# A change to a kernel

A Trainium2 kernel in raw Bass. Each change is traced through the code before it is run; then its result is given, and at the end why.

## The inputs

From the reference program:

~~~python
D_MODEL = 1024
BATCH = 1
SEQ = 1024
DEPTH = 1
HEAD_DIM = 64
N_SWA_HEADS = 8
N_SWA_KV = 2
WINDOW = 128
BLOCK = 128
N_DSA_HEADS = 4
N_IDX_HEADS = 4
IDX_DIM = 64
TOPK_MAX = 256
N_MEM_HEADS = 4
MEM_LEN = 256
N_BRANCH = 3
D_FF = 4 * D_MODEL
ROPE_THETA = 10000.0
EPS = 1e-6
SWA_WIDTH = N_SWA_HEADS * HEAD_DIM
SWA_KV_WIDTH = N_SWA_KV * HEAD_DIM
DSA_WIDTH = N_DSA_HEADS * HEAD_DIM
MEM_WIDTH = N_MEM_HEADS * HEAD_DIM
IN_SPLITS = (SWA_WIDTH, SWA_KV_WIDTH, SWA_KV_WIDTH,
             DSA_WIDTH, HEAD_DIM, HEAD_DIM,
             N_IDX_HEADS * IDX_DIM, IDX_DIM, N_IDX_HEADS,
             MEM_WIDTH, N_BRANCH * D_MODEL)
D_IN = sum(IN_SPLITS)
D_MIX = D_MODEL
D_MLSTM = D_MIX // 2
D_POOL = D_MIX - D_MLSTM
N_MLSTM_HEADS = 4
HEAD_DIM_2 = D_MLSTM // N_MLSTM_HEADS
POOL_WINDOWS = (2, 4, 8, 16)
N_POOL_GROUPS = len(POOL_WINDOWS)
POOL_GROUP_DIM = D_POOL // N_POOL_GROUPS
N_DIRS = 2
N_GATE_COLS = N_DIRS * 2 * N_MLSTM_HEADS
D_FF_2 = 4 * D_MODEL
CHUNK = 128
def setup_inputs(seed=0):
    out = dict(first_inputs(seed))
    for name, value in second_inputs(seed + 1).items():
        if name != "x":
            out[name + "_2"] = value
    return out
def setup_inputs(seed=0):
    import zlib
    import numpy as np
    out = dict(_drawn_inputs(seed))
    spreads = {}
    factors = {'g_mix': 5.251,
     'b_gate': 8.0,
     'sinks': 33.816,
     'g_mem': 8.0,
     'g_mlp': 2.777,
     'b_igate_2': 41.58,
     'g_head_2': 5.01}
    for name, (base, spread) in spreads.items():
        noise = np.random.default_rng([zlib.crc32(name.encode()), seed]).standard_normal(out[name].shape)
        drawn = base * np.exp(spread * noise) if base else spread * noise
        out[name] = __import__('jax').numpy.asarray(drawn.astype(out[name].dtype))
    for name, factor in factors.items():
        out[name] = (out[name] * factor).astype(out[name].dtype)
    return out
~~~

## The kernel

This version passes the check below. Parts that the changes do not touch are left out, as marked.

~~~python
import numpy as np
import concourse.bass as bass
from concourse import mybir
from contextlib import ExitStack
def build(nc, a, out):
    f32, f32r, i32 = mybir.dt.float32, mybir.dt.float32r, mybir.dt.int32
    ALU = mybir.AluOpType
    ACT = mybir.ActivationFunctionType
    AX = mybir.AxisListType
    ds = bass.ds
    P = 128
    S, D = 1024, 1024
    NT, KT = S // P, D // P
    HALF = 512
# ... lines 15 to 19 left out
    FC = 8
# ... lines 21 to 30 left out
    x1_d = nc.dram_tensor("x1_scratch", (P, NT, D), f32).ap()
    mod_d = nc.dram_tensor("mod_scratch", (24, 256), f32).ap()
    rows_d = nc.dram_tensor("rows_scratch", (2, 8, S), f32).ap()
    so_d = nc.dram_tensor("sig_o_scratch", (512, S), f32).ap()
    yh_d = nc.dram_tensor("yb_hi_scratch", (512, S), f32).ap()
    yl_d = nc.dram_tensor("yb_lo_scratch", (512, S), f32).ap()
    ctx = ExitStack()
    with ctx:
        BASE = (nc.sbuf_base + 31) // 32 * 32
        def at(name, shape, dt, offset):
            return nc.alloc_sbuf_tensor_at(name, shape, dt, offset=BASE + offset)
# ... lines 42 to 48 left out
        SLOT = 32768
        s0, s1, s2, s3 = [SLOT0 + i * SLOT for i in range(4)]
        MISC = SLOT0 + 4 * SLOT
# ... lines 52 to 54 left out
        mcur = [MISC]
# ... lines 56 to 88 left out
        hss = misc("hss", [P, 3, 32])
        nd = misc("nd", [P, 2, 4])
        smask = misc("smask", [P, 256])
        rowv = misc("rowv", [P, D])
        c_gmix, c_gmem, c_bgate, c_gmlp, c_gmix2, c_gffn2, c_ghead, c_pool, c_c = \
# ... lines 94 to 134 left out
        ptd = [at("dsa_probsT0", [P, 8, P], f32, s3), at("dsa_probsT1", [P, 8, P], f32, mcur[0] - 4096)]
        oT = [act_pair("oT0", s0), act_pair("oT1", s1)]
# ... lines 137 to 144 left out
        xs = at("xs", [P, NT, D], f32, s0)
        xn = at("xn", [P, NT, D], f32, s1)
        junk1 = at("junk1", [P, D], f32, s1 + 28672)
        junk2 = at("junk2", [P, D], f32, s3 + 28672)
        rowf = at("last_gain", [P, D], f32, s3 + 24576)
        h2 = [act_pair("h2_0", s2), act_pair("h2_1", s3)]
        hid = [(at(f"hid{h}_hi", [P, 4, HALF], f32r, s1 + h * 16384),
                at(f"hid{h}_lo", [P, 4, HALF], f32r, s1 + h * 16384 + 8192)) for h in range(2)]
        qhT = at("qhT", [P, 4, S], f32, s0)
        khT = at("khT", [P, 4, S], f32, s0 + 16384)
        vx = at("vx", [P, NT, 4, P + 1], f32, s1)
        PADDED = S + 16
        up = at("up", [P, PADDED], f32, s1 + 16544)
        tp = [at("pool_a", [P, PADDED], f32, s1 + 20704), at("pool_b", [P, PADDED], f32, s1 + 24864)]
        yb = [(at(f"yb{i}_hi", [P, 512], f32r, s1 + 20704 + 4160 * i),
               at(f"yb{i}_lo", [P, 512], f32r, s1 + 22752 + 4160 * i)) for i in range(2)]
        wp = at("wp", [P, 4, P], f32, s1 + 29536)
# ... lines 162 to 167 stand in the diff
        rrev = at("row_cm_rev", [8, S], f32, s2 + 24576)
        rtmp = at("row_tmp", [8, S], f32, s2 + 28672)
        hsum = [at("hsum0", [P, 4, 512], f32, s2 + 8192), at("hsum1", [P, 4, 512], f32, s3 + 8192)]
        Cx = at("Cx", [P, 2, 4, P + 1], f32, s1 + 16544)
        vw = at("vw", [P, 2, 4, P + 1], f32, s1 + 20704)
        Nx = at("Nx", [P, 2, 4, P + 1], f32, s1 + 24864)
        kn = [at(f"kn{c}", [P, 512], f32, (s2 if c < 4 else s3 + 16384) + 2048 * (c % 4)) for c in range(8)]
        Ew = at("Ew", [P, 2, 512], f32, s3 + 24576)
        ROWV = mcur[0] - 4096
# ... lines 177 to 179 left out
        qc = at("qcols", [P, 3, 8, 8], f32, ROWV + 512)
        bc = at("bcast", [P, 8, 17], f32, ROWV + 1280)
# ... lines 182 to 188 stand in the diff
        def sem(name):
            return ctx.enter_context(nc.semaphore(name))
        w_in = [sem(f"w_in{i}") for i in range(NRAW)]
        w_hi, w_lo = sem("w_hi"), sem("w_lo")
        group_done, group_free = sem("group_done"), sem("group_free")
        vec_in, mem_in, mask_made, ident_made, ifr_made = [sem(n) for n in
            ("vec_in", "mem_in", "mask_made", "ident_made", "ifr_made")]
        x_in = [sem(f"x_in{i}") for i in range(4)]
        n_ss, n_v, n_sq, n_rs, n_xn, n_tr, n_hi, n_lo = [sem("norm_" + n) for n in
            ("sums", "inv", "sqrt", "rstd", "xn", "tr", "hi", "lo")]
        pos_f, cols_tr, cols_ok, tab = sem("pos_f"), sem("cols_tr"), sem("cols_ok"), sem("tab")
        tab_r, tab_s = sem("tab_r"), sem("tab_s")
        r_ab, r_q, r_tr, r_ev, qm_raw = [sem(n) for n in ("rope_ab", "rope_q", "rope_tr", "rope_ev", "qm_raw")]
        kvm_ev = sem("kvm_ev")
        at_sc, at_s, at_mx, at_ex, at_p, at_tr, at_pt, at_pv, at_oh, at_ol = [sem("at_" + n) for n in
            ("sc", "s", "mx", "ex", "p", "tr", "pt", "pv", "oh", "ol")]
        at_od = [sem("at_od0"), sem("at_od1")]
        bg_ok = sem("bg_ok")
        ada_r, ada_t = sem("ada_rows"), sem("ada_tr")
        chain = sem("chain")
        is_sc, is_r, is_s = sem("isc_scores"), sem("isc_relu"), sem("isc_sum")
        g_sig, g_out = sem("gate_sig"), [sem("gate_out0"), sem("gate_out1")]
        d_sc, d_s, d_mx, d_ex, d_p, d_tr, d_pt, d_pv, d_oh, d_ol = [sem("dsa_" + n) for n in
            ("sc", "s", "mx", "ex", "p", "tr", "pt", "pv", "oh", "ol")]
        sel_done = sem("sel_done")
        ada_in, ada_mm, ada_e, ada_c, ada_ok = [sem("ada_in0"), sem("ada_in1")], sem("ada_mm"), sem("ada_e"), sem("ada_c"), sem("ada_ok")
        o_in = sem("o_in")
        row_in, x_gain, x_kept = sem("row_in"), sem("x_gain"), sem("x_kept")
        n_mod = sem("norm_mod")
        so_out = [sem("so_out0"), sem("so_out1")]
        wp_in, p_in, p_mix, p_mm, p_hi, p_lo, p_out = [sem("pool_" + n) for n in
            ("w", "in", "mix", "mm", "hi", "lo", "out")]
        gb_in, c_made, vx_one, l_g2, l_rev, l_tr, l_rows, l_e, l_l, l_mp, l_colt, l_colj, l_col, l_ec, l_ce = [
            sem("lstm_" + n) for n in ("gb", "const", "one", "g2", "rev", "tr", "rows", "e", "l", "mp", "colt", "colj",
                                       "col", "ec", "ce")]
        m_s, m_b, m_e, m_x, m_vw, m_sw, m_p1, m_p2, m_nf, m_h, m_p3, m_c = [sem("rec_" + n) for n in
            ("s", "b", "e", "x", "vw", "sw", "p1", "p2", "nf", "h", "p3", "c")]
# ... lines 226 to 233 stand in the diff
        st_in, st_m, st_s, st_hi, st_lo = [sem("st_in0"), sem("st_in1")], sem("st_m"), sem("st_s"), sem("st_hi"), sem("st_lo")
        xs_in, x_add = [sem("xs_in0"), sem("xs_in1")], sem("x_add")
        f_hi, f_lo, f_r, _ = sem("ff_hi"), sem("ff_lo"), sem("ff_relu"), None
# ... lines 237 to 242 left out
        C_PS, C_PD, C_OUT, C_FF = 11, 12, 13, 15
        GG, GP, GO, GF = 36, 84, 132, 148
        ISC = [(b, h) for b in range(2, NT) for h in range(4)]
        DSA = [(b, h) for b in range(NT) for h in range(4)]
        gstage = [at(f"gstage{i}", [P, 512], f32, mcur[0] - 4096 + 2048 * i) for i in range(2)]
        C_V, C_G, C_O, C_U, C_K, C_QH, C_OUT2, C_FF2 = 31, 32, 33, 34, 35, 36, 37, 39
        GV, GG2, GOO, GU, GQ, GO2, GF2 = 340, 348, 352, 360, 376, 384, 400
        MU = [(s_, d) for s_ in range(8) for d in range(2)]
        C_MEM, C_Q, C_KVQ, C_QM, C_IDX, C_GATE = 0, 1, 2, 3, 4, 5
        WIDTH = {C_QM: 256, C_IDX: 452, C_G: P}
        FIRST = [kpieces(a["w_mem_kv"][0], 0, 512), kpieces(w1, 0, 512), kpieces(w1, 512, 512),
                 kpieces(w1, 1476, 256), kpieces(w1, 1024, 452)]
        UNITS = [("swa", b, g) for b in range(NT) for g in range(2)] + [("mem", b, 0) for b in range(NT)]
# ... lines 256 to 258 left out
        def _(sp):
# ... lines 260 to 265 left out
            for j in range(4):
                sp.dma_start(xin[:, 2 * j:2 * j + 2, :], x_v[:, 2 * j:2 * j + 2, :]).then_inc(x_in[j], 16)
# ... lines 268 to 303 left out
            for n in range(16):
# ... lines 305 to 311 left out
                if n == 8:
                    sp.wait_ge(group_done, GP + 24)
                    for t in range(5):
                        sp.dma_start(xs[:, t, :], x_v[:, t, :]).then_inc(xs_in[0], 16)
# ... lines 316 to 319 left out
            for t in range(5, 8):
                sp.dma_start(xs[:, t, :], x_v[:, t, :]).then_inc(xs_in[1], 16)
            load_chunk(C_OUT + 1, kpieces(a["w_out"][0], 512, 512))
            def load_ff(c0, win, wout):
                with sp.Fori(0, FC) as i:
                    for p in range(8):
                        load_piece(2 * i + c0, p, win[p * P:(p + 1) * P, ds(i * 512, 512)])
                    for p in range(8):
                        load_piece(2 * i + c0 + 1, p, wout[ds(i * 512 + (p // 2) * P, P), (p % 2) * 512:(p % 2 + 1) * 512])
            load_ff(C_FF, a["w_mlp_in"][0], a["w_mlp_out"][0])
            win2 = a["w_in_2"][0]
            load_chunk(C_V, kpieces(win2, 1024, 512))
            for t in range(NT):
                sp.wait_ge(x_gain, t + 1)
                sp.dma_start(x1_d[:, t, :], xs[:, t, :]).then_inc(x_kept, 16)
            load_chunk(C_G, kpieces(win2, 2048, P))
# ... lines 336 to 343 left out
            load_chunk(C_QH, kpieces(win2, 0, 512))
            load_chunk(C_OUT2, kpieces(a["w_out_2"][0], 0, 512))
            sp.wait_ge(group_done, GO2)
# ... lines 347 to 349 left out
            load_chunk(C_OUT2 + 1, kpieces(a["w_out_2"][0], 512, 512))
            sp.wait_ge(m_h, 16)
            sp.wait_ge(p_out, 16 * 16)
# ... lines 353 to 370 stand in the diff
                sp.wait_ge(x_gain, 9 + t)
                sp.dma_start(o_v[:, t, :], xs[:, t, :]).then_inc(out_done, 16)
            sp.wait_ge(out_done, 16 * 8)
        @block.gpsimd
        def _(pool):
# ... lines 376 to 386 left out
            for i in range(32):
                f = float(np.power(np.float32(10000.0), -np.float32(i) / np.float32(32), dtype=np.float32))
                last = nc.gpsimd.memset(ifr[:, i:i + 1], f)
            last.then_inc(ifr_made, 1)
# ... lines 391 to 393 left out
            def rotate(o, h0, n, m, dup):
                for lo, op in ((0, ALU.subtract), (32, ALU.add)):
                    x = A[:, h0:h0 + n, lo:lo + 32]
                    y = B[:, h0:h0 + n, 32 - lo:64 - lo]
# ... lines 398 to 431 left out
            def split_lo(c, par):
                for p in range(8):
                    pool.wait_ge(w_hi, 8 * c + p + 1)
                    nc.gpsimd.tensor_tensor(W[par][1][:, p, :], raw[:, p % NRAW, :], W[par][0][:, p, :].bitcast(f32),
                                            ALU.subtract).then_inc(w_lo, 1)
# ... lines 437 to 442 left out
            pool.dma_start(brows[:, :], a["b_ada_2"][0].rearrange("(n c) -> n c", c=256)).then_inc(b_in, 16)
            pool.wait_ge(ada_r, 1)
            pool.dma_start(mod_d, mrows[:, :]).then_inc(mod_out, 16)
            for n in range(16):
                G = stage[n // 8][n % 2]
                pool.wait_ge(st_m, n + 1)
                nc.gpsimd.tensor_tensor(G[:, 0, :], G[:, 0, :], G[:, 1, :], ALU.add).then_inc(st_s, 1)
                pool.wait_ge(st_s, 2 * n + 1)
                nc.gpsimd.tensor_tensor(G[:, 0, :], G[:, 0, :], G[:, 2, :], ALU.add).then_inc(st_s, 1)
# ... lines 452 to 477 left out
            for g in range(4):
                for h in range(2):
                    pool.wait_ge(p_lo, 2 * g + h + 1)
                    for d, o in ((yh_d, yb[g % 2][0]), (yl_d, yb[g % 2][1])):
                        pool.dma_start(d[g * P:(g + 1) * P, h * HALF:(h + 1) * HALF], o[:, :].bitcast(f32)).then_inc(p_out, 16)
            pool.wait_ge(group_done, GO2)
# ... lines 484 to 493 left out
            for m, (s_, d) in enumerate(MU[:14]):
                if m >= 2:
                    pool.wait_ge(m_p3, m - 1)
                c = 7 * d + s_ * (1 - 2 * d)
                for h in range(4):
                    l = nc.gpsimd.tensor_scalar(vw[:, d, h, :], vx[:, c, h, :], ec[:, 1, s_, 4 * d + h:4 * d + h + 1],
                                                None, ALU.mult)
                l.then_inc(m_vw, 1)
            pool.wait_ge(m_h, 16)
            pool.wait_ge(mod_out, 16)
            row(rowv, mod_row(2))
            pool.wait_ge(x_add, 152)
            row(rowv, mod_row(5))
            pool.wait_ge(group_done, GF2 + 24 * (FC - 1) + 8)
            row(rowf, a["g_final_2"].rearrange("(o n) -> o n", o=1))
        @block.scalar
        def _(act):
            A_ = nc.scalar.activation
            def split_hi(c, par, used):
                for p in range(8):
                    act.wait_ge(w_in[p % NRAW], 16 * (2 * c + p // NRAW + 1))
                    if p == 0 and used is not None:
                        act.wait_ge(group_done, used)
                    n = WIDTH.get(c, 512) if isinstance(c, int) else 512
                    A_(W[par][0][:, p, 0:n], raw[:, p % NRAW, 0:n], ACT.Copy).then_inc(w_hi, 1)
            def norm_sums(src, tiles, base, first, n0):
                for j, t in enumerate(tiles):
                    if n0 + j:
                        act.wait_ge(n_ss, n0 + j)
                    if first(j) is not None:
                        act.wait_ge(*first(j))
                    A_(junk[:, :], src[:, j, :], ACT.Square, accum_out=ss[:, base + j:base + j + 1]).then_inc(n_ss, 1)
            def norm_hi(n0, groups):
                for n, (dst, gain, w) in enumerate(groups):
                    act.wait_ge(n_tr, n0 + n + 1)
                    A_(dst, XB[(n0 + n) % 4][:, 0:w], ACT.Copy, scale=cols[:, gain:gain + 1]).then_inc(n_hi, 1)
            norm_sums(memx, range(2), 8, lambda j: (mem_in, 16) if j == 0 else None, 0)
            norm_sums(xin, range(8), 0, lambda j: (x_in[j // 2], 16) if j % 2 == 0 else None, 2)
# ... lines 532 to 561 left out
            def att_exp(u):
# ... lines 563 to 565 left out
                for i in range(4):
                    A_(pr[:, u % 3, i, 0:nk], pr[:, u % 3, i, 0:nk], ACT.Exp, bias=nm[:, u % 2, i:i + 1],
                       accum_out=rs[:, u % 2, i:i + 1])
# ... lines 569 to 643 left out
            def dsa_exp(u):
# ... lines 645 to 647 left out
                A_(pd[:, u % 3, 0:n], pd[:, u % 3, 0:n], ACT.Exp, bias=nm[:, 0, u % 3:u % 3 + 1],
                   accum_out=rs[:, 0, u % 3:u % 3 + 1]).then_inc(d_ex, 1)
# ... lines 650 to 669 left out
            for n in range(16):
                h, j = n // 8, n % 8
                if n == 15:
                    split_hi(C_OUT, 1, GO)
                act.wait_ge(st_s, 2 * n + 2)
                A_(mT[h][0][:, j, :], stage[h][n % 2][:, 0, :], ACT.Copy).then_inc(st_hi, 1)
            split_hi(C_OUT + 1, 0, GO)
            split_hi(C_FF, 1, GO + 8)
            def stats(j, h, junk, ready):
                for q in range(4):
                    t = 4 * h + q
                    act.wait_ge(*ready(t))
                    act.wait_ge(n_ss, 10 + 4 * j + q)
# ... lines 683 to 692 stand in the diff
                        act.wait_ge(group_done, i * 24 + (g0 + n + 1))
                        A_(x, x, ACT.Relu).then_inc(f_r, 1)
                        act.wait_ge(f_r, 2 * m + 1)
                        A_(x, x, ACT.Square).then_inc(f_r, 1)
                        act.wait_ge(f_r, 2 * m + 2)
# ... lines 698 to 713 stand in the diff
                    x = XB[(n0 + n) % 4][:, :]
                    act.wait_ge(n_tr, n0 + n + 1)
                    A_(x, x, ACT.Identity, scale=amod[:, a0 + k:a0 + k + 1], bias=modc[:, b0 + k:b0 + k + 1])\
                        .then_inc(n_mod, 1)
                    act.wait_ge(n_mod, m0 + n + 1)
                    A_(h2[h][0][:, k, :], x, ACT.Copy).then_inc(n_hi, 1)
            summed = lambda x0: lambda t: (x_add, x0 + 16 * (FC - 1) + 2 * t + 2)
            stats(2, 0, junk2, summed(8))
            stats(3, 0, junk2, lambda t: (x_gain, t + 1))
# ... lines 723 to 732 stand in the diff
            act.wait_ge(x_kept, 16 * 8)
            for n in range(4):
                act.wait_ge(group_done, GG2 + n + 1)
                A_(grow[:, 256 * n:256 * n + 256], bank[n][0:16, 0:256], ACT.Copy).then_inc(group_free, 1)
            split_hi(C_U, 0, GOO)
            for n in range(8):
# ... lines 739 to 744 left out
                act.dma_start(so_d[(n // 2) * P:(n // 2 + 1) * P, (n % 2) * 512:(n % 2 + 1) * 512], ogst[n % 2][:, :])\
# ... lines 746 to 751 left out
            split_hi(C_K, 1, GU)
            act.wait_ge(vx_one, 1)
            for g in range(4):
                for h in range(2):
                    act.wait_ge(group_done, GU + 4 * g + h + 1)
# ... lines 757 to 759 left out
                act.wait_ge(group_free, GU + 4 * g + 2)
# ... lines 761 to 763 left out
                    for b in range(2):
                        act.wait_ge(so_out[b], 16 * 4)
# ... lines 766 to 771 stand in the diff
                for h in range(2):
                    n = 2 * g + h
                    act.wait_ge(p_mm, n + 1)
                    if n:
                        act.wait_ge(p_out, 32 * n)
                    x = XB[n % 2][:, :]
# ... lines 778 to 784 stand in the diff
                A_(qhT[:, n // 2, (n % 2) * 512:(n % 2 + 1) * 512], bank[n % 4][:, :], ACT.Copy, scale=qscale)\
                    .then_inc(group_free, 1)
# ... lines 787 to 789 left out
            split_hi(C_OUT2 + 1, 0, GO2)
            def weights(m):
                s_, d = MU[m]
                act.wait_ge(m_e, m + 1)
                for h in range(4):
# ... lines 795 to 800 stand in the diff
                    weights(m + 1)
                act.wait_ge(m_p1, m + 1)
                if m >= 2:
                    act.wait_ge(m_h, m - 1)
# ... lines 805 to 816 stand in the diff
                A_(yT[n // 4][0][:, n % 4, :], yv[:, n % 2, :], ACT.Copy).then_inc(y_hi, 1)
# ... lines 818 to 826 stand in the diff
        def _(dve):
            tt, tsc, stt = nc.vector.tensor_tensor, nc.vector.tensor_scalar, nc.vector.scalar_tensor_tensor
# ... lines 829 to 833 left out
            def split_lo(c, par):
                for p in range(8):
                    n = WIDTH.get(c, 512) if isinstance(c, int) else 512
                    dve.wait_ge(w_hi, 8 * c + p + 1)
                    tt(W[par][1][:, p, 0:n], raw[:, p % NRAW, 0:n], W[par][0][:, p, 0:n].bitcast(f32),
                       ALU.subtract).then_inc(w_lo, 1)
            def norm_rstd(lo, hi, k):
                v, r, s = rst[:, 2, lo:hi], rst[:, 1, lo:hi], rst[:, 0, lo:hi]
                link(tsc(v, ss[:, lo:hi], 1.0 / D, EPS, ALU.mult, ALU.add))
# ... lines 843 to 846 left out
                link(tsc(r, r, -0.5, 1.5, ALU.mult, ALU.add))
                link(tt(s, s, r, ALU.mult))
            def norm_lo(n0, groups):
                for n, (hi, lo, gain, w) in enumerate(groups):
                    dve.wait_ge(n_hi, n0 + n + 1)
                    stt(lo, XB[(n0 + n) % 4][:, 0:w], cols[:, gain:gain + 1], hi.bitcast(f32), ALU.mult,
                        ALU.subtract).then_inc(n_lo, 1)
# ... lines 854 to 860 left out
            nc.vector.tensor_copy(posT[:, :], XB[0][:, P:P + NT]).then_inc(cols_ok, 1)
# ... lines 862 to 977 left out
            def count_from(bits, op=ALU.is_ge):
                for b in range(2, NT):
                    n = (b + 1) * P
                    count[0] += 1
                    tsc(cmpj[:, 0:n], isc[b][:, :], bits[:, b - 2:b - 1].bitcast(f32), None, op, ALU.add,
                        accum_out=cnt[:, b - 2:b - 1]).then_inc(chain, 1)
# ... lines 984 to 995 left out
            def step(base=None):
                c0 = count[0]
# ... lines 998 to 1019 left out
            def select(b):
                n, s_, t_ = (b + 1) * P, isc[b][:, :], thr[:, b - 2:b - 1].bitcast(f32)
# ... lines 1022 to 1025 left out
                stt(s_, s_, t_, rel[:, 0:n], ALU.is_le, ALU.subtract).then_inc(sel_done, 1)
                dve.wait_ge(sel_done, b - 1)
            def dsa_masked(u):
# ... lines 1029 to 1034 left out
                X = XB[2 * (u % 2)]
# ... lines 1036 to 1069 left out
            dve.wait_ge(b_in, 16)
            tt(mrows[:, :], bank[3][0:NPC, 0:256], brows[:, :], ALU.add).then_inc(ada_r, 1)
# ... lines 1072 to 1074 left out
            for n in range(16):
# ... lines 1076 to 1084 left out
                if n == 15:
                    dve.wait_ge(w_lo, 8 * (C_PD + 1))
                    split_lo(C_OUT, 1)
# ... lines 1088 to 1094 left out
            def half_rows(h):
                for t in range(4 * h, 4 * h + 4):
                    tsc(xn[:, t, :], xs[:, t, :], rst[:, 0, t:t + 1], None, ALU.mult).then_inc(n_xn, 1)
            for c in range(2):
                split_lo(C_OUT + 1 + c, c)
                for t in range(NT):
# ... lines 1101 to 1106 left out
                    x = xs[:, t, 512 * c:512 * c + 512]
                    tt(x, x, bank[g % 4][:, :], ALU.add).then_inc(group_free, 1)
                    if c == 1:
                        dve.wait_ge(group_free, g + 1)
                        dve.sem_inc(x_add, 1)
                        if t == 5:
# ... lines 1113 to 1129 stand in the diff
                        for m in range(2):
                            g = i * 24 + (g0 + 8 + 2 * t + m)
                            x = xs[:, t, 512 * m:512 * m + 512]
                            dve.wait_ge(group_done, g + 1)
                            dve.wait_ge(x_add, i * 16 + (x0 + 2 * t + m))
                            if k:
                                b = bank[(2 * t + m) % 4][:, :]
                                tt(b, b, rowv[:, 512 * m:512 * m + 512], ALU.mult).then_inc(gt_x, 1)
                                dve.wait_ge(gt_x, i * 16 + (17 + 2 * t + m))
                            tt(x, x, bank[(2 * t + m) % 4][:, :], ALU.add).then_inc(x_add, 1)
                            dve.wait_ge(x_add, i * 16 + (x0 + 2 * t + m + 1))
# ... lines 1141 to 1150 stand in the diff
                dve.wait_ge(x_gain, g0 + t + 1)
            def first_half_gained(j, rows, g0, gain):
                def behind(t):
                    if t == 4:
                        half_rstd(j, 0)
                        dve.wait_ge(row_in, 16 * rows)
                        gained(0, g0, gain)
                    elif t == 5:
                        gained(1, g0, gain)
                        gained(2, g0, gain)
# ... lines 1161 to 1167 stand in the diff
                    dve.wait_ge(n_hi, n0 + n + 1)
                    tt(h2[h][1][:, k, :], XB[(n0 + n) % 4][:, :], h2[h][0][:, k, :].bitcast(f32), ALU.subtract)\
                        .then_inc(n_lo, 1)
            for i, (g, sc) in enumerate(((c_gmix2, 8), (c_gffn2, 32))):
                link(tsc(amod[:, 8 * i:8 * i + 8], modc[:, sc:sc + 8], 1.0, None, ALU.add))
                link(tt(amod[:, 8 * i:8 * i + 8], amod[:, 8 * i:8 * i + 8], cols[:, g:g + 8], ALU.mult))
# ... lines 1174 to 1182 stand in the diff
            link(nc.vector.memset(gsel[:, :, :], 0.0))
            for i in range(2):
                for d in range(2):
                    l = nc.vector.tensor_copy(gsel[:, 2 * i + d, 4 * d:4 * d + 4], ident[0:16, 8 * d + 4 * i:8 * d + 4 * i + 4])
            l.then_inc(l_g2, 1)
            for c in (C_G, C_O, C_U):
                split_lo(c, c % 2)
# ... lines 1190 to 1192 left out
            for h in range(2):
                hsl = slice(512 * h, 512 * h + 512)
                tsc(rg[:, hsl], XB[h][0:8, :], gbias[:, 0:1], None, ALU.add)
                l = tsc(rbb[:, hsl], XB[2 + h][0:8, :], gbias[:, 1:2], None, ALU.add)
# ... lines 1197 to 1200 left out
            for s_ in range(8):
                x = rbb[:, s_ * P:(s_ + 1) * P]
                l = nc.vector.tensor_tensor_scan(x, x, zero[0:8, 0:1].broadcast_to([8, P]), 0.0, ALU.add, ALU.add)
# ... lines 1204 to 1206 left out
            for s_ in range(8):
                x, e = rg[:, s_ * P:(s_ + 1) * P], (s_ + 1) * P
# ... lines 1209 to 1223 left out
            link(tt(ec[:, 2, :, :], qc[:, 1, :, :], qc[:, 2, :, :], ALU.add))
            link(tsc(ec[:, 2, :, :], ec[:, 2, :, :], -1.0, None, ALU.mult))
            tt(ec[:, 3, :, :], mp, cl, ALU.subtract).then_inc(l_ce, 1)
            for g in range(4):
# ... lines 1228 to 1232 left out
                for e in range(g + 1):
# ... lines 1234 to 1237 left out
                    link(tt(dst[:, lo_:hi_], src[:, lo_ + s0_:hi_ + s0_], src[:, lo_ + s1_:hi_ + s1_], ALU.add))
                    src = dst
                for t in range(win // 2):
                    x = src[:, 8 + t:9 + t]
                    link(tsc(x, x, win / (win // 2 + t), None, ALU.mult))
                    if t:
                        x = src[:, 8 + S - t:9 + S - t]
# ... lines 1245 to 1255 stand in the diff
            dve.wait_ge(c_made, 8)
            def masked(m):
                s_, d = MU[m]
# ... lines 1259 to 1261 left out
                tt(Ew[:, d, :].rearrange("p (h t) -> p h t", h=4), bank[1][:, :].rearrange("p (h t) -> p h t", h=4),
                   dmask[:, d:d + 1, :].broadcast_to([P, 4, P]), ALU.add).then_inc(m_e, 1)
            def weighted(m):
                s_, d = MU[m]
# ... lines 1266 to 1270 left out
            for m, (s_, d) in enumerate(MU):
                c = 7 * d + s_ * (1 - 2 * d)
                if m < 15:
                    masked(m + 1)
                if m < 14:
# ... lines 1276 to 1279 left out
                    for h in range(4):
                        l = stt(Cx[:, d, h, :], Cx[:, d, h, :], ec[:, 3, s_, 4 * d + h:4 * d + h + 1],
                                bank[6 + h // 2][:, (h % 2) * 129:(h % 2 + 1) * 129], ALU.mult, ALU.add)
# ... lines 1283 to 1287 left out
                if m:
                    dve.wait_ge(m_h, m)
                for h in range(4):
                    l = stt(Nx[:, d, h, :], bank[4 + h // 2][:, (h % 2) * 129:(h % 2 + 1) * 129],
                            ec[:, 0, s_, 4 * d + h:4 * d + h + 1], Nx[:, d, h, :], ALU.mult, ALU.add)
# ... lines 1293 to 1295 left out
                link(tt(nd[:, d, :], nd[:, d, :], ec[:, 2, s_, 4 * d:4 * d + 4], ALU.max))
                link(nc.vector.reciprocal(nd[:, d, :], nd[:, d, :]))
                for h in range(4):
                    o = hsum[c // 4][:, c % 4, h * P:(h + 1) * P]
                    if s_ < 4:
                        l = tsc(o, Nx[:, d, h, 0:P], nd[:, d, h:h + 1], None, ALU.mult)
# ... lines 1302 to 1312 stand in the diff
            dve.wait_ge(y_rt, 1)
            link(tt(r_, q_, q_, ALU.mult))
            link(tt(r_, r_, v_, ALU.mult))
            link(tsc(r_, r_, -0.5, 1.5, ALU.mult, ALU.add))
            link(tt(q_, q_, r_, ALU.mult))
            for t in range(NT):
                x = hsum[t // 4][:, t % 4, :].rearrange("p (h e) -> p h e", h=4)
                tt(x, x, hss[:, 0, 4 * t:4 * t + 4].unsqueeze(2).broadcast_to([P, 4, P]), ALU.mult).then_inc(y_n, 2)
            for n in range(8):
                dve.wait_ge(y_tr, n + 1)
                dve.wait_ge(y_sg[n % 2], 16 * (n // 2 + 1))
                if n >= 2:
                    dve.wait_ge(y_lo, n - 1)
                stt(yv[:, n % 2, :], XB[n % 4][:, :], cols[:, c_ghead + n % 4:c_ghead + n % 4 + 1], sg[:, n % 2, :],
                    ALU.mult, ALU.mult).then_inc(y_v2, 1)
                dve.wait_ge(y_hi, n + 1)
# ... lines 1329 to 1341 stand in the diff
                    tt(x, x, b, ALU.add).then_inc(x_add, 1)
                    dve.wait_ge(x_add, 136 + 8 * c + t + 1)
                    dve.sem_inc(group_free, 1)
                    if c == 1 and t == 5:
# ... lines 1346 to 1356 stand in the diff
        @block.tensor
        def _(pe):
            mm = nc.tensor.matmul
            def product(out, pairs):
                n = len(pairs)
                for i, ((lh, ll), (rh, rl)) in enumerate(pairs):
                    mm(out, lh, rh, start=(i == 0), stop=False)
                    mm(out, lh, rl, start=False, stop=False)
                    last = mm(out, ll, rh, start=False, stop=(i == n - 1))
                return last
# ... lines 1367 to 1372 left out
            def transposes(n0, groups, first):
                for n, tiles in enumerate(groups):
                    if n0 + n >= 4:
                        pe.wait_ge(n_lo, n0 + n - 3)
                    if first(n):
                        pe.wait_ge(*first(n))
                    for j, src in enumerate(tiles):
                        l = nc.tensor.transpose(XB[(n0 + n) % 4][:, j * P:(j + 1) * P], src, ident[:, :])
# ... lines 1381 to 1384 left out
            nc.tensor.transpose(XB[0][:, P:P + NT], posf[:, :], ident[0:NT, 0:NT]).then_inc(cols_tr, 1)
# ... lines 1386 to 1591 left out
            def norm_transposes(n0, x0, h):
                transposes(n0 + 8 * h, [[xn[:, 4 * h + j, k * P:(k + 1) * P] for j in range(4)] for k in range(8)],
                           lambda n: (n_xn, x0 + 4 * (h + 1)) if n == 0 else None)
                pe.wait_ge(n_lo, n0 + 8 * h + 8)
            def ff(c0, g0, k, n0, x0):
                pa, pb = c0 % 2, 1 - c0 % 2
                def chunk(i, first):
                    chunk_ready(2 * i + c0)
                    for n in range(8):
                        h, f = n // 4, n % 4
                        if first and n == 4:
                            norm_transposes(n0, x0, 1)
                        group(i * 24 + (g0 + n), n % 4, 512,
                              [((W[pa][0][:, q, f * P:(f + 1) * P], W[pa][1][:, q, f * P:(f + 1) * P]),
                                (h2[h][0][:, q, :], h2[h][1][:, q, :])) for q in range(8)])
                    chunk_ready(2 * i + (c0 + 1))
                    for t in range(NT):
                        h, q = t // 4, (t % 4) * P
                        if t % 4 == 0:
                            pe.wait_ge(f_lo, i * 8 + (8 * FC * k + 4 * (h + 1)))
                        for m in range(2):
                            group(i * 24 + (g0 + 8 + 2 * t + m), (2 * t + m) % 4, 512,
                                  [((hid[h][0][:, f, q:q + P], hid[h][1][:, f, q:q + P]),
                                    (W[pb][0][:, 2 * f + m, :], W[pb][1][:, 2 * f + m, :])) for f in range(4)])
                norm_transposes(n0, x0, 0)
                chunk(0, True)
                with pe.Fori(1, FC) as i:
                    chunk(i, False)
# ... lines 1620 to 1630 left out
            def by_token(c, g0, width, act_, second_half=None):
                par = c % 2
                chunk_ready(c)
                for t in range(NT):
                    if t == 4 and second_half:
                        second_half()
                    group(g0 + t, t % 4, width, [(tok(act_, k, t), (W[par][0][:, k, 0:width], W[par][1][:, k, 0:width]))
                                                 for k in range(8)])
# ... lines 1639 to 1697 left out
            pe.wait_ge(group_free, GO2)
# ... lines 1699 to 1701 left out
            def exponents(m):
                s_, d = MU[m]
# ... lines 1704 to 1711 left out
            def scores(m):
                s_, d = MU[m]
# ... lines 1714 to 1752 left out
            for n in range(8):
                pe.wait_ge(y_n, 8 * (n // 4 + 1))
                if n >= 4:
                    pe.wait_ge(y_v2, n - 3)
                for j in range(4):
# ... lines 1758 to 1766 stand in the diff
        "w_proj_dsa", "w_proj_mem", "w_out", "g_mlp", "w_mlp_in", "w_mlp_out", "g_final", "c_2", "w_ada_2",
        "b_ada_2", "g_mix_2", "w_in_2", "b_igate_2", "b_fgate_2", "g_head_2", "w_pool_2", "pool_scale_2",
# ... lines 1769 to 1782 left out
~~~

## The check

Each version is built for the chip and then run in the instruction-level simulator with its race detector on. The run must end, and the outputs must be finite and agree with the reference within bounds. A version can fail by a data race, a semaphore race, a deadlock, NaN or inf, wrong values, a read of memory that it has not written, or a refusal by the build. The simulator fills memory that was never written with NaN and refuses most reads of bytes that still belong to an earlier tile.

## Change 1, to the kernel above

~~~diff
--- before.py
+++ after.py
@@ -162,6 +162,7 @@
         rg, rbb, rcm, rrev0, rtmp0 = [at("row_" + n, [8, S], f32, s0 + 4096 * i)
                                       for i, n in enumerate(("g", "b", "cm", "cm_rev0", "tmp0"))]
         ogst = [at(f"ogate_stage{i}", [P, 512], f32, s0 + 20480 + 2048 * i) for i in range(2)]
+        hjunk = at("head_junk", [P, P], f32, mcur[0] - 4096 + 3072)
         grow = at("gate_rows", [16, S], f32, s0 + 28672)
         gsel = at("gate_sel", [16, 4, 8], f32, mcur[0] - 4096 + 2848)
         sel8a = at("sel8a", [8, 8, P], f32, s0 + 24576)
@@ -182,7 +183,6 @@
         ec = at("ecols", [P, 4, 8, 8], f32, ROWV + 1824)
         sg = at("sg", [P, 2, 512], f32, s1 + 16544)
         yv = at("yv", [P, 2, 512], f32, s1 + 20640)
-        sqj = at("sqj", [P, 2, 512], f32, s1 + 24736)
         yT = [act_pair("yT0", s2), act_pair("yT1", s3)]
         bank = [ctx.enter_context(nc.psum_tensor(f"bank{i}", [P, 512], f32)) for i in range(8)]
         XB = bank[4:]
@@ -226,8 +226,9 @@
         m_nx = sem("rec_nx")
         rows_out, rows_in = sem("rows_out"), sem("rows_in")
         k_tr, k_n = sem("keys_tr"), sem("keys_n")
-        y_sq, y_v, y_rt, y_n, y_tr, y_v2, y_hi, y_lo, yb_in, x2_in = [sem("y_" + n) for n in
-            ("sq", "v", "rt", "n", "tr", "v2", "hi", "lo", "b_in", "x_in")]
+        y_sq, y_v, y_rt, y_n, y_tr, y_v2, y_hi, y_lo = [sem("y_" + n) for n in
+            ("sq", "v", "rt", "n", "tr", "v2", "hi", "lo")]
+        yb_in, x2_in = [[sem(f"{n}{i}") for i in range(2)] for n in ("yb_in", "x2_in")]
         y_sg = [sem("y_sg0"), sem("y_sg1")]
         gt_x, b_in, mod_out = sem("gt_x"), sem("mod_bias_in"), sem("mod_out")
         out_done = sem("out_done")
@@ -353,18 +354,19 @@
             sp.wait_ge(so_out[0], 16 * 4)
             sp.wait_ge(so_out[1], 16 * 4)
             sp.wait_ge(x_kept, 16 * 8)
-            sp.dma_start(xs[:, :, :], x1_d).then_inc(x2_in, 16)
             for n in range(8):
+                h = n // 4
                 if n >= 2:
                     sp.wait_ge(y_v2, n - 1)
-                sp.dma_start(sg[:, n % 2, :], so_d[(n % 4) * P:(n % 4 + 1) * P, (n // 4) * HALF:(n // 4 + 1) * HALF])\
+                sp.dma_start(sg[:, n % 2, :], so_d[(n % 4) * P:(n % 4 + 1) * P, h * HALF:(h + 1) * HALF])\
                     .then_inc(y_sg[n % 2], 16)
-            sp.wait_ge(y_n, 16)
-            sp.wait_ge(y_tr, 8)
-            for h in range(2):
-                for o, d in zip(yT[h], (yh_d, yl_d)):
-                    sp.dma_start(o[:, 4:8, :].bitcast(f32), d[:, h * HALF:(h + 1) * HALF]
-                                 .rearrange("(k p) q -> p k q", p=P)).then_inc(yb_in, 16)
+                if n in (5, 7):
+                    h = (n - 5) // 2
+                    sp.wait_ge(y_tr, 4 * h + 4)
+                    for o, d in zip(yT[h], (yh_d, yl_d)):
+                        sp.dma_start(o[:, 4:8, :].bitcast(f32), d[:, h * HALF:(h + 1) * HALF]
+                                     .rearrange("(k p) q -> p k q", p=P)).then_inc(yb_in[h], 16)
+                    sp.dma_start(xs[:, 4 * h:4 * h + 4, :], x1_d[:, 4 * h:4 * h + 4, :]).then_inc(x2_in[h], 16)
             load_ff(C_FF2, a["w_ff1_2"][0], a["w_ff2_2"][0])
             o_v = out[0].rearrange("(t p) d -> p t d", p=P)
             for t in range(NT):
@@ -683,10 +685,9 @@
                     A_(junk[:, :], xs[:, t, :], ACT.Square, accum_out=ss[:, t:t + 1]).then_inc(n_ss, 1)
                 act.wait_ge(n_v, 3 + j)
                 A_(rst[:, 0, 4 * h:4 * h + 4], rst[:, 1, 4 * h:4 * h + 4], ACT.Sqrt).then_inc(n_sq, 1)
-            def ff(c0, g0, k):
-                def chunk(i, last):
-                    split_hi(2 * i + (c0 + 1), 1 - c0 % 2, i * 24 + g0)
-                    for n in range(8):
+            def ff(c0, g0, k, second_half):
+                def hidden(i, n0):
+                    for n in range(n0, n0 + 4):
                         h, f = n // 4, n % 4
                         x = bank[n % 4][:, :]
                         m = i * 8 + (8 * FC * k + n)
@@ -698,16 +699,27 @@
                         if f == 0:
                             act.wait_ge(group_done, i * 24 + (g0 - 8 + 8 * h))
                         A_(hid[h][0][:, f, :], x, ACT.Copy).then_inc(f_hi, 1)
+                def chunk(i, last):
+                    split_hi(2 * i + (c0 + 1), 1 - c0 % 2, i * 24 + g0)
+                    hidden(i, 0)
+                    hidden(i, 4)
                     if not last:
                         split_hi(2 * i + (c0 + 2), c0 % 2, i * 24 + (g0 + 8))
-                with act.Fori(0, FC - k) as i:
+                hidden(0, 0)
+                second_half()
+                split_hi(c0 + 1, 1 - c0 % 2, g0)
+                hidden(0, 4)
+                split_hi(c0 + 2, c0 % 2, g0 + 8)
+                with act.Fori(1, FC - k) as i:
                     chunk(i, False)
                 if k:
                     chunk(FC - 1, True)
             for h in range(2):
                 stats(h, h, junk1, lambda t: (x_add, 1 + t))
-            norm_hi(24, [(h2[h][0][:, k, :], c_gmlp + k, 512) for h in range(2) for k in range(8)])
-            ff(C_FF, GF, 0)
+            def norm2_hi(h):
+                norm_hi(24 + 8 * h, [(h2[h][0][:, k, :], c_gmlp + k, 512) for k in range(8)])
+            norm2_hi(0)
+            ff(C_FF, GF, 0, lambda: norm2_hi(1))
             def norm_mod_hi(n0, m0, a0, b0, half):
                 for n in range(8 * half, 8 * half + 8):
                     h, k = n // 8, n % 8
@@ -723,10 +735,11 @@
             stats(4, 1, junk2, summed(8))
             norm_mod_hi(40, 0, 0, 0, 0)
             stats(5, 1, junk2, lambda t: (x_gain, t + 1))
-            norm_mod_hi(40, 0, 0, 0, 1)
             qscale = float(np.float32(P ** -0.5))
-            split_hi(C_G, 0, GV)
             for n in range(8):
+                if n == 4:
+                    norm_mod_hi(40, 0, 0, 0, 1)
+                    split_hi(C_G, 0, GV)
                 act.wait_ge(group_done, GV + n + 1)
                 A_(vx[:, n, :, 0:P], bank[n % 4][:, :].rearrange("p (h e) -> p h e", e=P), ACT.Copy).then_inc(group_free, 1)
             split_hi(C_O, 1, GG2)
@@ -766,6 +779,8 @@
                 for h in range(2):
                     act.wait_ge(group_done, GU + 4 * g + 2 + h + 1)
                     A_(khT[:, g, h * 512:(h + 1) * 512], bank[2 + h][:, :], ACT.Copy).then_inc(group_free, 1)
+                if g == 3:
+                    split_hi(C_QH, 0, GU + 14)
                 if g == 0:
                     act.wait_ge(l_ce, 1)
                     A_(ec[:, :, :, :], ec[:, :, :, :], ACT.Exp).then_inc(l_ec, 1)
@@ -778,7 +793,6 @@
                     A_(x, x, ACT.Copy, scale=cols[:, c_pool + g:c_pool + g + 1]).then_inc(p_hi, 1)
                     act.wait_ge(p_hi, 2 * n + 1)
                     A_(yb[g % 2][0][:, :], x, ACT.Copy).then_inc(p_hi, 1)
-            split_hi(C_QH, 0, GU + 14)
             split_hi(C_OUT2, 1, GQ)
             for n in range(8):
                 act.wait_ge(group_done, GQ + n + 1)
@@ -795,6 +809,16 @@
                     x = Ew[:, d, h * P:(h + 1) * P]
                     l = A_(x, x, ACT.Exp, bias=qc[:, 0, s_, 4 * d + h:4 * d + h + 1])
                 l.then_inc(m_x, 1)
+            def head_squares(m):
+                s_, d = MU[m]
+                c = 7 * d + s_ * (1 - 2 * d)
+                act.wait_ge(m_h, m + 1)
+                for h in range(4):
+                    n = 4 * (m - 8) + h
+                    if n:
+                        act.wait_ge(y_sq, n)
+                    A_(hjunk[:, :], hsum[c // 4][:, c % 4, h * P:(h + 1) * P], ACT.Square,
+                       accum_out=hss[:, 2, 4 * c + h:4 * c + h + 1]).then_inc(y_sq, 1)
             weights(0)
             for m, (s_, d) in enumerate(MU):
                 if m < 15:
@@ -805,12 +829,10 @@
                 for j in range(2):
                     l = A_(Nx[:, d, 2 * j:2 * j + 2, :], bank[2 + j][:, 0:258].rearrange("p (h e) -> p h e", h=2), ACT.Copy)
                 l.then_inc(m_nx, 1)
-            act.wait_ge(m_h, 16)
-            for t in range(NT):
-                if t >= 2:
-                    act.wait_ge(y_v, t - 1)
-                A_(sqj[:, t % 2, :], hsum[t // 4][:, t % 4, :], ACT.Square).then_inc(y_sq, 1)
-            act.wait_ge(y_v, 9)
+                if m > 8:
+                    head_squares(m - 1)
+            head_squares(15)
+            act.wait_ge(y_v, 1)
             A_(hss[:, 0, :], hss[:, 1, :], ACT.Sqrt).then_inc(y_rt, 1)
             for n in range(8):
                 act.wait_ge(y_v2, n + 1)
@@ -818,9 +840,8 @@
             split_hi(C_FF2, 1, GO2 + 8)
             for h in range(2):
                 stats(6 + h, h, junk1, lambda t: (x_add, 136 + 8 + 1 + t))
-            for h in range(2):
-                norm_mod_hi(56, 16, 8, 24, h)
-            ff(C_FF2, GF2, 1)
+            norm_mod_hi(56, 16, 8, 24, 0)
+            ff(C_FF2, GF2, 1, lambda: norm_mod_hi(56, 16, 8, 24, 1))
             for h in range(2):
                 stats(8 + h, h, junk2, summed(152))
         @block.vector
@@ -1113,17 +1134,23 @@
                             half_rstd(0, 0)
                             half_rows(0)
             half_rstd(1, 1)
-            half_rows(1)
-            def ff(c0, g0, k, x0, behind):
-                def chunk(i, last):
-                    split_lo(2 * i + (c0 + 1), 1 - c0 % 2)
-                    for n in range(8):
+            def ff(c0, g0, k, x0, behind, second_half):
+                def hidden(i, n0):
+                    for n in range(n0, n0 + 4):
                         h, f = n // 4, n % 4
                         dve.wait_ge(f_hi, i * 8 + (8 * FC * k + n + 1))
                         tt(hid[h][1][:, f, :], bank[n % 4][:, :], hid[h][0][:, f, :].bitcast(f32), ALU.subtract)\
                             .then_inc(f_lo, 1)
                         dve.wait_ge(f_lo, i * 8 + (8 * FC * k + n + 1))
                         dve.sem_inc(group_free, 1)
+                def chunk(i, last, first=False):
+                    if first:
+                        hidden(i, 0)
+                        second_half()
+                    split_lo(2 * i + (c0 + 1), 1 - c0 % 2)
+                    if not first:
+                        hidden(i, 0)
+                    hidden(i, 4)
                     if not (last and k):
                         split_lo(2 * i + (c0 + 2), c0 % 2)
                     for t in range(NT):
@@ -1141,10 +1168,14 @@
                             dve.sem_inc(group_free, 1)
                         if last:
                             behind(t)
-                with dve.Fori(0, FC - 1) as i:
+                chunk(0, False, True)
+                with dve.Fori(1, FC - 1) as i:
                     chunk(i, False)
                 chunk(FC - 1, True)
-            norm_lo(24, [(h2[h][0][:, k, :], h2[h][1][:, k, :], c_gmlp + k, 512) for h in range(2) for k in range(8)])
+            def norm2_lo(h):
+                norm_lo(24 + 8 * h, [(h2[h][0][:, k, :], h2[h][1][:, k, :], c_gmlp + k, 512) for k in range(8)])
+            norm2_lo(0)
+            half_rows(1)
             def gained(t, g0, gain):
                 link(tsc(xs[:, t, :], xs[:, t, :], rst[:, 0, t:t + 1], None, ALU.mult))
                 tt(xs[:, t, :], xs[:, t, :], gain[:, :], ALU.mult).then_inc(x_gain, 1)
@@ -1161,7 +1192,7 @@
                     elif t == 6:
                         gained(3, g0, gain)
                 return behind
-            ff(C_FF, GF, 0, 8, first_half_gained(2, 1, 0, rowv))
+            ff(C_FF, GF, 0, 8, first_half_gained(2, 1, 0, rowv), lambda: norm2_lo(1))
             def norm_mod_lo(n0, half):
                 for n in range(8 * half, 8 * half + 8):
                     h, k = n // 8, n % 8
@@ -1174,9 +1205,9 @@
             half_rstd(3, 0)
             half_rows(0)
             half_rstd(4, 1)
+            norm_mod_lo(40, 0)
             for t in range(4, 8):
                 gained(t, 0, rowv)
-            norm_mod_lo(40, 0)
             half_rstd(5, 1)
             half_rows(1)
             norm_mod_lo(40, 1)
@@ -1245,11 +1276,12 @@
                         link(tsc(x, x, win / (win // 2 + t), None, ALU.mult))
                 stt(tp[(g + 1) % 2][:, 8:8 + S], src[:, 8:8 + S], 1.0 / win, up[:, 8:8 + S], ALU.mult, ALU.subtract)\
                     .then_inc(p_mix, 1)
+                if g == 3:
+                    split_lo(C_QH, 0)
                 for h in range(2):
                     m = 2 * g + h
                     dve.wait_ge(p_hi, 2 * m + 2)
                     tt(yb[g % 2][1][:, :], XB[m % 2][:, :], yb[g % 2][0][:, :].bitcast(f32), ALU.subtract).then_inc(p_lo, 1)
-            split_lo(C_QH, 0)
             split_lo(C_OUT2, 1)
             split_lo(C_OUT2 + 1, 0)
             dve.wait_ge(l_ec, 1)
@@ -1302,11 +1334,7 @@
                     else:
                         l = stt(o, Nx[:, d, h, 0:P], nd[:, d, h:h + 1], o, ALU.mult, ALU.add)
                 l.then_inc(m_h, 1)
-            for t in range(NT):
-                dve.wait_ge(y_sq, t + 1)
-                nc.vector.tensor_reduce(out=hss[:, 2, 4 * t:4 * t + 4], in_=sqj[:, t % 2, :].rearrange("p (h e) -> p h e", h=4),
-                                        axis=AX.X, op=ALU.add).then_inc(y_v, 1)
-            dve.wait_ge(y_v, 8)
+            dve.wait_ge(y_sq, 32)
             v_, r_, q_ = hss[:, 2, :], hss[:, 1, :], hss[:, 0, :]
             link(tsc(v_, v_, 1.0 / P, EPS, ALU.mult, ALU.add))
             nc.vector.reciprocal(r_, v_).then_inc(y_v, 1)
@@ -1329,13 +1357,14 @@
                 tt(yT[n // 4][1][:, n % 4, :], yv[:, n % 2, :], yT[n // 4][0][:, n % 4, :].bitcast(f32), ALU.subtract)\
                     .then_inc(y_lo, 1)
             dve.wait_ge(row_in, 16 * 2)
-            dve.wait_ge(x2_in, 16)
             for c in range(2):
                 if c == 1:
                     split_lo(C_FF2, 1)
                 for t in range(NT):
                     g = GO2 + 8 * c + t
                     dve.wait_ge(group_done, g + 1)
+                    if c == 0 and t % 4 == 0:
+                        dve.wait_ge(x2_in[t // 4], 16)
                     x, b = xs[:, t, 512 * c:512 * c + 512], bank[g % 4][:, :]
                     tt(b, b, rowv[:, 512 * c:512 * c + 512], ALU.mult).then_inc(gt_x, 1)
                     dve.wait_ge(gt_x, 8 * c + t + 1)
@@ -1346,11 +1375,10 @@
                         half_rstd(6, 0)
                         half_rows(0)
             half_rstd(7, 1)
+            norm_mod_lo(56, 0)
             half_rows(1)
-            norm_mod_lo(56, 0)
-            norm_mod_lo(56, 1)
             dve.wait_ge(row_in, 16 * 3)
-            ff(C_FF2, GF2, 1, 152, first_half_gained(8, 4, 8, rowf))
+            ff(C_FF2, GF2, 1, 152, first_half_gained(8, 4, 8, rowf), lambda: norm_mod_lo(56, 1))
             half_rstd(9, 1)
             for t in range(4, 8):
                 gained(t, 8, rowf)
@@ -1758,9 +1786,11 @@
                     l = nc.tensor.transpose(XB[n % 4][:, j * P:(j + 1) * P], hsum[n // 4][:, j, (n % 4) * P:(n % 4 + 1) * P],
                                             ident[:, :])
                 l.then_inc(y_tr, 1)
-            pe.wait_ge(y_lo, 8)
-            pe.wait_ge(yb_in, 16 * 4)
-            by_token(C_OUT2, GO2, 512, yT)
+            def y_half(h):
+                pe.wait_ge(y_lo, 4 * h + 4)
+                pe.wait_ge(yb_in[h], 32)
+            y_half(0)
+            by_token(C_OUT2, GO2, 512, yT, lambda: y_half(1))
             by_token(C_OUT2 + 1, GO2 + 8, 512, yT)
             ff(C_FF2, GF2, 1, 56, 26)
 _INS = ["x", "mem", "positions", "g_mix", "w_in", "b_gate", "sinks", "g_mem", "w_mem_kv", "w_proj_swa",
~~~

### Trace

1. The hunks, in order.
   - `hjunk` is new: [P,128] f32 at `mcur[0] - 4096 + 3072`. `sqj` is removed.
   - `yb_in` and `x2_in` become pairs of semaphores.
   - SP: the `xs` reload and the `yT[h][:, 4:8]` loads are split by half and issued at n = 5 and 7.
   - ACT `ff`: `hidden` is split out, first trip peeled, second-half norm inside it. `norm_mod_hi(40, ..., 1)` and `split_hi(C_G, 0, GV)` move into the `vx` loop; `split_hi(C_QH)` moves to g == 3.
   - ACT `head_squares` replaces the eight `sqj` squares; `y_v` now counts to 1.
   - DVE: the same peeling, `half_rows(1)` later, `norm_mod_lo(40, 0)` earlier, `split_lo(C_QH)` earlier, the reduces removed, `x2_in` waited per half, `norm_mod_lo(56, 1)` inside `ff`.
   - PE: `y_half` replaces two whole waits.

2. Does the peeled first feed-forward chunk deadlock? PE transposes half 0, runs groups n = 0..3, then transposes half 1 at n == 4. ACT does `norm2_hi(0)`, then `hidden(0, 0)` for n = 0..3, then `norm2_hi(1)`. DVE does `norm2_lo(0)`, `half_rows(1)`, `hidden(0, 0)`, `norm2_lo(1)`. PE's half-1 transposes need `n_xn`, given by `half_rows(1)`, which precedes any wait on `f_hi`. Both `split`s of c0+1 come after the second half on ACT and DVE alike, and PE needs that chunk only after n = 7. The orders agree. The peeled trip 0 plus `Fori(1, FC - k)` covers 0..7 for k = 0, and 0..7 with the last chunk for k = 1. DVE does 0, 1..6, 7. Counts match.

3. Is `hid[0]` or `hid[1]` written over live `xn`? `hid[0]` lies at s1..s1+16383, that is `xn` tiles 0-3, and ACT writes it after eight `n_tr` of half 0. `hid[1]` is tiles 4-7, written after `norm2_hi(1)` has waited for all half-1 `n_tr`. `half_rows(1)` writes tiles 4-7 only. Closed by `act.wait_ge(n_tr, n0 + n + 1)`.

4. Does the `vx` loop clash with the delayed half? `vx[:, n]` takes 2064 bytes, so n = 0..3 ends at s1+8256, inside `xn` tiles 0-3, already transposed for half 0. n = 7 ends at s1+16512, which touches tile 4 by 128 bytes, but ACT passes `norm_mod_hi(40, ..., 1)` first at n == 4. PE's printed `by_token` has a `second_half` hook at t == 4; the C_V call itself is left out. Nothing printed conflicts. `split_hi(C_G, 0, GV)` writes W[0] while C_V = 31 uses W[1].

5. Is the earlier C_QH split safe? C_QH = 36 fills W[0], last read by C_U = 34. The wait is on `GU + 14`. ACT splits after evacuating K of g = 3, and DVE follows after `p_mix` of g = 3, before its p_hi waits. ACT's `split_hi` does not need `p_mix`; the `p_mm` wait comes after it. No cycle.

6. Do the `y_sq` counts work? `head_squares(m - 1)` runs for m = 9..15, so units 8..14, then unit 15 by itself. n = 4*(m-8)+h runs 0..31; each waits for `y_sq` at n, and DVE waits for 32. Unit 8 has s_ = 4, d = 0, c = 4; unit 9 has c = 3; unit 15 has s_ = 7, d = 1, c = 0. The second-pass units cover each c once, so all 32 columns of `hss[:, 2, :]` are written. In trip m ACT waits for `m_h` at m, after it has already issued Nx of m and weights of m+1; DVE needs only those for trip m-1. No cycle. `y_v` reaches 1 at the reciprocal, and ACT waits for 1.

7. Are the SP loads over `yT` and `xs` ordered? At n = 5, `y_tr` at 4 means `hsum0` (s2+8192..s2+16383) has been transposed, and the hi load [4:8] lands exactly there. `xs` tiles 0-3 replace `qhT`, finished with `m_h` at 16. At n = 7, `y_tr` at 8 frees `hsum1`. PE waits `y_lo` at 4 and `yb_in[h]` at 32, two loads of 16 on one semaphore, full count. DVE waits `x2_in[t // 4]` before the first use of each half at c = 0. These close.

8. Where does `hjunk` lie, and who else writes there? ROWV is `mcur[0] - 4096`. `qc` starts at ROWV+512, `bc` at +1280 with 544 bytes, `ec` at +1824 with 1024 bytes, ending at +2848; `gsel` takes 2848..2976. `hjunk` takes ROWV+3072..3583 and misses those. But ROWV is the 4096-byte region named for `rowv = misc("rowv", [P, D])`, the f32 row of 4096 bytes. That no later `misc` call moves `mcur` is in left-out lines; the name, the exact size, and the Pool's guard before reloading the row point to the same bytes. So `hjunk` is `rowv` columns 768..895.

9. When is `rowv` next written? The Pool queue prints
   `pool.wait_ge(m_h, 16)`
   `pool.wait_ge(mod_out, 16)`
   `row(rowv, mod_row(2))`.
   `mod_out` is from much earlier. So the DMA may start as soon as DVE's last `m_h` increment arrives. That guard covered `ec`, whose last reader is DVE before `m_h` 16, and `qc`, whose ACT reads precede it.

10. Are the ACT writes to `hjunk` finished by then? `head_squares(15)` itself begins with `act.wait_ge(m_h, m + 1)`, that is 16, the same event that releases the DMA. It then issues four Square activations, each writing `hjunk`, chained by `y_sq` 28, 29, 30, up to 32. The Pool waits for no `y_sq`. Could `row` hold a wait inside? Its body is not printed; it is a generic helper also used for `rowf`, and neither call site nor the diff names `y_sq`. Nothing orders the DMA write of ROWV+3072..3583 against these four ACT writes, on any schedule.

11. Does a later wait hide it? DVE waits `row_in` at 32 before multiplying by `rowv`, which orders the reader after the DMA, and DVE's `y_sq` 32 orders the reader after ACT. Neither orders the DMA against ACT. If a square lands after the row, `rowv[:, 768:896]` holds squared heads and the output projection is scaled by them. The Trainium skill's overview page says engines are independent and unsynchronised access to one memory is a hazard unless a semaphore lies between; here both sides hang from the same increment. The removed `sqj` lay at s1+24736, outside this row, so this overlap is new.

12. Weighing: the reordering of halves, the split loads and the counts hold in the printed lines. The scratch for head squares shares bytes with the row that the Pool queue reloads at `m_h` 16, and unit 15's four writes begin at the same count. The race detector is expected to report two unordered writes to `rowv`/`hjunk` before any value comparison.

Verdict before the run: it fails with a data race (chance of passing: 6 in 100).

### Result

The version failed with a data race.

~~~text
RaceCondition: Single-core race (core 0)
WRITE(rowv_82) without proper synchronization with prior op WRITE(head_junk_181) which is Activation instruction #1326, but this WRITE is only synchronized with Activation instructions through #1321. The current op is SDMA packets on SWDGE queue 0 (qPoolDynamic) engines 0,1,2,3,4,5,6,7,8,9,10,11,12,13,14,15 (#69 on engine 0).
Prior Instruction I-4000 : ACT Activation wait:S[y_sq]>=28 out=[dt.float32@head_junk_181_set:[[128, 128], [1, 128]], dt.float32@hss_79_set+64:[[96, 128], [1, 1]]] in=[dt.float32@hsum0_187_set:[[2048, 128], [1, 128]], 0, 1, 0] func=ActivationFunctionType.Square  update:S[y_sq]++1
Current Instruction I-1740 :  PL DMACopy wait:S[mod_out]>=16 out=[dt.float32@rowv_82_set:[[1024, 128], [1, 1024]]] in=[dt.float32@mod_scratch_set+2048:[[0, 128], [1, 1024]]] queue=qPoolDynamic mode=Copy oob_is_err=True cce_op=AluOpType.bypass single_packet=False ant_dge_precooked=False  update:S[row_in]+=16
~~~

## Trying a fix

Steps 8 to 10 found this fault: `head_junk_181` shares bytes with `rowv_82`, and the square in the message, waiting for `y_sq` at 28, is `head_squares(15)`'s first. The Pool queue must also wait for all 32 squares; waiting there leaves the new scratch and early squares intact.

~~~diff
--- before.py
+++ after.py
@@ -503,4 +503,5 @@
                 l.then_inc(m_vw, 1)
             pool.wait_ge(m_h, 16)
+            pool.wait_ge(y_sq, 32)
             pool.wait_ge(mod_out, 16)
             row(rowv, mod_row(2))
~~~

`y_sq` gets exactly 32 increments, one per square, so the wait orders every `hjunk` write before the row load and no later increment can disturb it. ACT reaches 32 without needing `row_in`, so no cycle arises. The remaining risk is a second fault behind the first, in the split `xs` and `yT` loads or the second peeled feed-forward; their printed waits and counts agree, so passing is likely. Chance of passing: 90 in 100.

The patched version passed the check.

The run confirms that the patched version passes in the simulator; it was not run on a chip. The patch cures the fault and gives up the overlap of the row load with the last head squares. "must also wait" in the cause is too strong: a scratch outside the row, as `sqj` was, would remove the shared bytes too. The older `m_h` wait is now implied, since `head_squares(15)` waits for that count itself.

## Why change 1 failed

A write that reuses another engine's scratch has to be ordered after that engine's last access to it, by a wait on that engine's completion count or on an event that follows it; the event that starts that engine gives no such order. The Trainium skill's overview says that engines synchronise only through semaphores. Before the change, `sqj` at `s1 + 24736` lay outside the row, so the same Pool waits sufficed. A chip is exposed too: a square landing after the row leaves squares in `rowv`, which DVE multiplies into the output projection.

The trace in hindsight. The forecast was right. Steps 8 to 10 decided it. Step 10 is false in "neither call site nor the diff names `y_sq`": the diff names it in `head_squares` and in `dve.wait_ge(y_sq, 32)`; what holds is that no printed Pool line of the failing version does. Step 10 also counts four open writes; by the message's two Activation instruction numbers, which leave room for four between them, unit 14's four squares were likely open as well. Step 8 rested on left-out `misc` lines and step 10 on the unseen body of `row`; the message bears out both, and the patched version passed. Step 4's C_V call and step 7's `act_pair` layout were also not printed. Step 5 is likely false in "ACT's `split_hi` does not need `p_mix`": by `16 * (2 * c + p // NRAW + 1)`, `raw` holds half of a chunk's eight pieces, so the later loads, whose waits are left out, have to follow DVE's `split_lo(C_QH, 0)`, which comes after `p_mix` of g = 3. That makes no cycle, and the patched run ended.

To carry over. When scratch is placed by raw offset inside a buffer that another queue reloads, check that the reload waits on the new writer's completion count or on an event ordered after it, and not just on the event that also starts that writer.
